# A change to a kernel

A Trainium2 kernel in raw Bass. Each change is traced through the code before it is run; then its result is given, and at the end why.

## The inputs

From the reference program:

~~~python
D_MODEL = 2048
BATCH = 1
SEQ = 256
DEPTH = 1
GDN_HEADS = 8
GDN_HEAD_DIM = 128
GDN_WIDTH = GDN_HEADS * GDN_HEAD_DIM
GDN_CONV = 4
GDN_CHUNK = 64
MOBA_HEADS = 8
MOBA_HEAD_DIM = 128
MOBA_WIDTH = MOBA_HEADS * MOBA_HEAD_DIM
MOBA_BLOCK = 256
MOBA_TOPK = 3
MOBA_QBLOCK = 64
ROPE_THETA = 500000.0
ROPE_DIM = MOBA_HEAD_DIM // 4
D_FF = 5632
FFN_CONV = 3
NORM_EPS = 1e-6
NEG_INF = -1e30
IN_SPLITS = (3 * GDN_WIDTH, GDN_HEADS, GDN_HEADS, GDN_WIDTH, 3 * MOBA_WIDTH, D_MODEL, D_MODEL)
IN_DIM = sum(IN_SPLITS)
DEPTH_2 = 2
D_MIX = D_MODEL
HEAD_DIM = 128
N_HEADS_A = 8
N_HEADS_B = 8
D_A = N_HEADS_A * HEAD_DIM
D_B = N_HEADS_B * HEAD_DIM
IDX_HEADS = 16
IDX_DIM = 64
TOPK_MAX = 256
Q_BLOCK = 128
RET_CHUNK = 128
N_BUCKETS = 32
MAX_EXACT = 16
MAX_DISTANCE = 128
ROPE_BASE = 10000.0
EPS = 1e-6
IN_SIZES = (D_A, HEAD_DIM, HEAD_DIM, D_A, IDX_HEADS * IDX_DIM, IDX_DIM, IDX_HEADS, D_B, D_B, D_B, D_B)
_drawn_inputs = setup_inputs
def setup_inputs(seed=0):
    out = dict(first_inputs(seed))
    for name, value in second_inputs(seed + 1).items():
        if name != "x":
            out[name + "_2"] = value
    return out
def setup_inputs(seed=0):
    import zlib
    import numpy as np
    out = dict(_drawn_inputs(seed))
    spreads = {}
    factors = {'ln1': 4.019,
     'gdn_norm': 7.1,
     'ln2': 3.595,
     'ffn_conv_bias': 6.709,
     'b_mod_2': 2.699,
     'q_norm_gain_2': 8.0,
     'k_norm_gain_2': 8.0,
     'ret_norm_gain_2': 5.429,
     'rel_bias_2': 4.74}
    for name, (base, spread) in spreads.items():
        noise = np.random.default_rng([zlib.crc32(name.encode()), seed]).standard_normal(out[name].shape)
        drawn = base * np.exp(spread * noise) if base else spread * noise
        out[name] = jnp.asarray(drawn.astype(out[name].dtype))
    for name, factor in factors.items():
        out[name] = (out[name] * factor).astype(out[name].dtype)
    return out
~~~

## The kernel

This version passes the check below. Parts that the changes do not touch are left out, as marked.

~~~python
import math
from contextlib import ExitStack
import concourse.bass as bass
from concourse import mybir
import numpy as np
F32 = mybir.dt.float32
BF16 = mybir.dt.bfloat16
F32R = mybir.dt.float32r
I32 = mybir.dt.int32
ALU = mybir.AluOpType
ACT = mybir.ActivationFunctionType
AX = mybir.AxisListType.X
ADD, SUB, MUL, MAX, MIN = ALU.add, ALU.subtract, ALU.mult, ALU.max, ALU.min
D = 2048
S = 256
KT = D // 128
# ... lines 17 to 26 left out
SPL = 128.0
# ... lines 28 to 33 left out
C_INV1, C_INV2, C_SG1, C_SG2, C_THR, NCONST = 928, 929, 930, 931, 932, 936
# ... lines 35 to 72 left out
    for hh in range(8):
# ... lines 74 to 83 left out
        self.sem, self.by, self.n, self.at, self.rehearsal = sem, by, 0, {}, True
    def begin(self):
        self.n, self.rehearsal = 0, False
    def step(self, *event):
        self.n += self.by
        self.at[event] = self.n
        return self.sem, self.by
    def after(self, *event):
        return self.sem, self.at.get(event, 1) if self.rehearsal else self.at[event]
class Slot:
    def __init__(self, at, landed=None, last=10 ** 6):
        self.at, self.landed, self.last, self.users = at, landed, last, []
# ... lines 96 to 98 left out
class Job:
    def __init__(self, kind, *at):
        self.kind, self.at, self.buf, self.hold = kind, at, {}, {}
        self.ps = self.block = self.half = None
    def now(self):
        j = Job(self.kind, *self.at)
        j.buf, j.hold, j.ps, j.block, j.half = dict(self.buf), dict(self.hold), self.ps, self.block, self.half
        return j
def mid(a, n):
    return a.unsqueeze(1).to_broadcast([a.shape[0], n, a.shape[1]])
def rep(a, n):
    return a.unsqueeze(2).to_broadcast([a.shape[0], a.shape[1], n])
# ... lines 111 to 115 left out
        program(nc, t, out, ctx)
PAUSES = {
    "xpose": (2, 1, 1), "setup": (2, 1, 1, 1, 1), "rope": (0, 2, 1), "moba": (1, 1, 1, 4, 2, 1, 1),
    "bd": (0, 3, 1), "convq": (0, 1, 1, 3, 2, 1), "convk": (0, 1, 1, 3, 2, 1), "convv": (0, 1, 1),
    "z": (0, 1), "gdn": (2, 1, 1, 1, 2) + 14 * (1,) + (1, 1, 1, 1, 1, 4, 1, 1), "merge": (0, 0, 1, 1),
# ... lines 121 to 134 stand in the diff
    "bd": ["", "", "+b -b@bd_dve.gcn"],
    "convq": ["", "", "+z", "", "+b", "-b@conv_act.root", "-z@conv_dve.inv"],
    "convv": ["", "", "+z", "-z@conv_dve.silu"],
    "z": ["+s", "-s@z_dve.silu"],
    "gdn": ["", "+a +b -a@gdn_dve.gl -b@gdn_act.br", "", "+a +b -a@gdn_dve.at3 -b@gdn_dve.qk3",
# ... lines 140 to 164 left out
def program(nc, t, out, ctx):
# ... lines 166 to 168 left out
    def signal(name, by=1):
        SG_[name] = Signal(ctx.enter_context(nc.semaphore(name)), by)
        return SG_[name]
# ... lines 172 to 176 left out
    bank = [ctx.enter_context(nc.psum_tensor(f"ps{i}", [128, 512], F32)) for i in range(8)]
    ring, ringr = twice("ring", [128, R1, CH])
    w1 = sb("w1", [128, R2, CH], F32R)
    X, XR = twice("X", [128, 2, D])
    hh, hhi = twice("hh", [128, KT, S])
    hlo = sb("hlo", [128, KT, S], F32R)
    cst = sb("cst", [128, NCONST])
# ... lines 184 to 202 left out
    ident = cst[:, C_ID:C_ID + 128]
# ... lines 204 to 210 left out
    flat2 = lambda v: v.rearrange("p a s -> p (a s)")
    pair = lambda v: v.rearrange("p (h s) -> p h s", h=2)
    ssq, ssf = sm[:, 0:8], sm[:, 352:360]
    rst, rs2 = sm[:, 8:12], sm[:, 360:364]
    eps_c, eps4_c, eps512_c, eps128_c = (sm[:, i:i + 1] for i in (12, 13, 14, 15))
    bd, gd, bet, gcn = two(sm[:, 16:48]), two(sm[:, 48:64]), two(sm[:, 64:80]), two(sm[:, 80:96])
# ... lines 217 to 224 left out
    gsp, shp = sm[:, 464:480], sm[:, 480:496]
    GQ, GK, GV = carve(0, 8, S), carve(2048, 8, S), carve(4096, 8, S)
    MQ, MK, MV = carve(6144, 8, S), carve(8192, 8, S), carve(10240, 2, GW)
# ... lines 228 to 276 left out
    def col(name, i):
        return VT[:, vec[name] + i:vec[name] + i + 1]
    def cols(name, i, n):
        return VT[:, vec[name] + i:vec[name] + i + n]
    in_x = [signal(f"in_x{i}", 16) for i in range(2)]
    in_const, in_vec0, in_vec, in_rows = (signal(f"in_{n}", 16) for n in ("const", "vec0", "vec", "rows"))
    own = [Slot((ring[:, i, :], ringr[:, i, :]), signal(f"in_ring{i}", 16)) for i in range(R1)]
    own_w1 = [Slot(w1[:, i, :]) for i in range(R2)]
    in_gate = [signal(f"in_gate{i}", 16) for i in range(2)]
    in_x2 = [signal(f"in_again{i}", 16) for i in range(2)]
    in_final, in_bias, in_decay, stored = (signal(n, 16) for n in ("in_final_norm", "in_bias", "in_decay", "stored"))
    in_lent = [signal(f"in_lent{i}", 16) for i in range(NLENT)]
    w1_done, w2_done, gemm = signal("w1_done"), signal("w2_done"), signal("gemm_done")
    mod_dve, modend_pe, modend_dve = signal("mod_dve"), signal("modend_pe"), signal("modend_dve")
# ... lines 291 to 297 stand in the diff
    moba_pe, moba_act, moba_dve = (signal(f"moba_{n}") for n in ("pe", "act", "dve"))
    bd_pe, bd_act, bd_dve = (signal(f"bd_{n}") for n in ("pe", "act", "dve"))
    conv_pe, conv_act, conv_dve = (signal(f"conv_{n}") for n in ("pe", "act", "dve"))
    z_act, z_dve = signal("z_act"), signal("z_dve")
    gdn_pe, gdn_act, gdn_dve, gdn_pool = (signal(f"gdn_{n}") for n in ("pe", "act", "dve", "pool"))
    gb_act, yb_dve = signal("gb_act"), signal("yb_dve")
    merge_act, merge_dve, merge_pool = (signal(f"merge_{n}") for n in ("act", "dve", "pool"))
    resid_dve, half_dve, down_dve = signal("resid_dve"), signal("half_dve"), signal("down_dve")
    up_act, up_dve, up_pool = (signal(f"up_{n}") for n in ("act", "dve", "pool"))
# ... lines 307 to 318 left out
    chunks, blocks, steps = [], [], []
    def add(w, c0, n, kt, orient, x, kind, at, need=None, dup=False, fresh=False, k0=0):
# ... lines 321 to 329 left out
    short, queue = [], []
# ... lines 331 to 335 left out
    norm_now, mod_uses, modends = [0], [], []
    def event(text, job):
        s, ev = text.split(".")
        return SG_[s], (ev, *job.at)
# ... lines 340 to 345 stand in the diff
            if seg == 0:
                return [("+", "s"), ("+", "b"), ("-", "s", [(norm_pe, ("bc", n))])]
            u = [("+", f"s{2 * seg - 2}")] if seg <= 8 else [("-", "b", [(norm_dve, ("s", n, 14))])]
            return u + ([("-", f"s{2 * seg - 4}", [(lo, ("lo", n, 2 * seg - 4))])] if seg > 1 else [])
        kinds = USES.get(job.kind, ())
        u = []
        for part in (kinds[seg] if seg < len(kinds) else "").split():
            name, _, given = part[1:].partition("@")
            u.append((part[0], name, [event(g, job) for g in given.split("&")] if given else None))
        return u
    def phase(job, seg):
        for sign, name, *given in uses_of(job, seg):
            pool = free_stages if name[0] in "sz" else free_banks
            if sign == "+":
                take(job, name, pool)
            else:
                pool.append((job.buf[name], given[0]))
        steps.append(("phase", job.now(), seg))
    def inline(kind, *at):
        job = Job(kind, *at)
        for seg in range(len(PAUSES.get(kind, ())) + 1):
            phase(job, seg)
    def enqueue(q, jobs, seg=0):
        q.append([[(j, s, (PAUSES[j.kind] + (0,))[s]) for j in jobs
                   for s in range(seg, len(PAUSES[j.kind]) + (j is jobs[-1]))], 0])
    def step_jobs():
        for q, n in ((short, len(short)), (queue, 2)):
            for line in q[:n]:
# ... lines 374 to 376 left out
                if line[0]:
                    job, seg, pause = line[0].pop(0)
# ... lines 379 to 386 left out
        kind, b, k, m = chunks[j]
# ... lines 388 to 401 left out
    def next_split():
        j = at_split[0]
        while j < len(chunks) and chunks[j][0] == "mod":
            j += 1
        while w1_free and w1_free[0][0].last < j:
            w1_free.pop(0)
        return j if w1_free and j < at_send[0] else None
    def ensure(j):
        while at_split[0] <= min(j, len(chunks) - 1):
# ... lines 411 to 418 stand in the diff
            s, after = raw_free.pop(0)
            j = at_send[0]
            if s.last < j:
                continue
# ... lines 423 to 427 left out
        kind, b, k, m = chunks[j]
# ... lines 429 to 449 left out
    def norm(meanwhile=()):
        for line in xlines:
            while line[0]:
                phase(*line[0].pop(0)[:2])
        xlines.clear()
        job = Job("norm", norm_now[0])
        for seg in range(10):
            phase(job, seg)
            if 2 * seg - 2 in meanwhile:
                ensure(meanwhile[2 * seg - 2])
        norm_now[0] += 1
    def evacuate(b):
        kind, at = b["kind"], b["at"]
# ... lines 463 to 477 left out
        for hf, job in enumerate(jobs):
# ... lines 479 to 493 left out
        if kind in ("resid", "down") or (kind == "oevac" and at[0] == 0):
# ... lines 495 to 506 left out
    def run_block(n, b, j):
# ... lines 508 to 510 left out
        b["clear"] = emptied[n % 2]
        while True:
            kind, cb, k0, m = chunks[j]
            if kind == "mod":
                ring_free(j)
# ... lines 516 to 522 stand in the diff
            ring_free(j)
            j += 1
            if k0 + m == b["kt"]:
                break
            step_jobs()
        emptied[n % 2] = evacuate(b)
        step_jobs()
# ... lines 530 to 551 stand in the diff
        add(W1, 4112 + 512 * blk, 512, KT, "CM", "h0", "rope", ("mq", blk), None if blk else [first_norm], fresh=not blk)
        add(W1, 5136 + 512 * blk, 512, KT, "CM", "h0", "rope", ("mk", blk))
        add(W1, 6160 + 512 * blk, 512, KT, "TM", "h0", "mv", (blk,))
    add(W1, 3072, 16, KT, "TM", "h0", "bd", (), [launch(*[Job("moba", hp) for hp in range(4)])])
    def qkv(blk):
        for kind, c0 in (("q", 0), ("k", 1024), ("v", 2048)):
            add(W1, c0 + 512 * blk, 512, KT, "CM", "h0", "conv", (kind, blk))
# ... lines 559 to 673 left out
    for at, c in puts:
        by.setdefault(at, []).append(c)
    chunks[:] = [x for i, c in enumerate(chunks) for x in (*by.get(i, ()), c)]
    for kind, b, k, m in chunks:
# ... lines 678 to 680 left out
    at = 0
    for n, b in enumerate(blocks):
        at = run_block(n, b, at)
    finish_jobs()
    def hold(e, J, *names):
        for name in names:
            for s, ev in J.hold[name]:
                e.wait_ge(*s.after(*ev))
    def st(J, name):
        return stg_buf[J.buf[name]]
    def pb(J, name):
        return bank[J.buf[name]]
    def normed(n):
        return norm_dve.after("lo", n, KT - 2)
    def x_ready(n, i, j):
        if n == 0:
            return in_x[i].after("x")
        return (resid_dve.after("x", i, j), down_dve.after("g", i, j), o_dve.after("x", 0, i, j))[n - 1]
# ... lines 699 to 719 left out
        kind, b, k, m = chunks[j]
# ... lines 721 to 754 left out
    def sync_program(e):
# ... lines 756 to 762 left out
        def loads(J, seg):
            e.dma_start(alog, t["gdn_a_log"].rearrange("a h -> (a h)").partition_broadcast(128)).then_inc(*in_rows.step("alog"))
            e.dma_start(dtb, t["gdn_dt_bias"].rearrange("a h -> (a h)").partition_broadcast(128)).then_inc(*in_rows.step("dtb"))
            e.dma_start(levf, t["cst"][:, C_LEV:NLOAD].rearrange("p (l n) -> p l n", l=7)).then_inc(*in_rows.step("lev"))
            e.dma_start(pos_i, t["positions"].rearrange("a s -> (a s)").partition_broadcast(128)).then_inc(*in_rows.step("all"))
# ... lines 768 to 770 left out
        def send(j):
# ... lines 772 to 776 left out
            c0 = b["c0"]
            for s, ev in held[j]:
                e.wait_ge(*s.after(*ev))
            if b["dup"]:
                h = n // 2
                e.dma_start(dst[:, :, 0:h], src[:, :, c0:c0 + h]).then_inc(*landed.step("half", j))
                e.dma_start(dst[:, :, h:n], src[:, :, c0:c0 + h]).then_inc(*landed.step("w", j))
            else:
                e.dma_start(dst, src[:, :, c0:c0 + n]).then_inc(*landed.step("w", j))
# ... lines 786 to 802 left out
        def bias(J, seg):
            if seg == 0:
# ... lines 805 to 815 left out
                in_bias.at[("all",)] = in_bias.n
        def oevac(J, seg):
            L, i, blk = J.at
            if L == 1:
                e.wait_ge(*o_dve.after("x", 1, i, blk))
# ... lines 821 to 831 stand in the diff
                send(*a)
            elif what == "phase" and a[0].kind in parts:
                parts[a[0].kind](*a)
        e.wait_ge(*stored.after(1, 3))
    def tensor_program(e):
        def fp(o, l, x, start=True, stop=True):
            return mm(e, o, l, x, start, stop)
# ... lines 839 to 865 left out
        def vt_block(J, name, k):
            n = min(128, VROWS - 128 * k)
            hold(e, J, name)
            e.transpose(pb(J, name)[:, 0:n], vst[0:n, k, :], ident[0:n, 0:n]).then_inc(*vt_pe.step(k))
        def vt(J, seg):
            e.wait_ge(*in_const.after("cst"))
            e.wait_ge(*in_vec0.after("all"))
            vt_block(J, "b", 0)
        def setup(J, seg):
            if seg == 1:
                e.wait_ge(*in_vec.after("all"))
# ... lines 877 to 883 left out
        def x_transposed(J, seg):
            n, j = J.at
            if seg in (1, 2):
                name, k = "ab"[seg - 1], 4 * j + 2 * (seg - 1)
                b = pb(J, name)
                hold(e, J, name)
                for i in range(2):
                    if seg == 1:
                        e.wait_ge(*x_ready(n, i, j))
                    for kk in range(2):
                        q = e.transpose(b[:, 256 * kk + 128 * i:256 * kk + 128 * i + 128],
                                        X[:, i, 128 * (k + kk):128 * (k + kk) + 128], ident)
                q.then_inc(*xpose_pe.step(f"t{seg - 1}", n, j))
        def norm(J, seg):
            n, = J.at
            if seg == 0:
                hold(e, J, "b")
                e.wait_ge(*norm_dve.after("dg", n, 1))
# ... lines 902 to 907 stand in the diff
                hold(e, J, "b")
                e.wait_ge(*rope_act.after("copy", name, hp))
                fp(pb(J, "b")[0:32, :], cst[0:32, C_PERM:C_PERM + 32], st(J, "s")[0:32, :]).then_inc(*rope_pe.step("swap", name, hp))
        def attend(J, L0, L1, sig, need):
# ... lines 912 to 920 left out
        def moba(J, seg):
# ... lines 922 to 946 left out
        def bd_job(J, seg):
# ... lines 948 to 951 left out
        def conv(J, seg):
            if seg == 4 and J.at[0] != "v":
                hold(e, J, "b")
                e.wait_ge(*conv_act.after("sq", *J.at))
# ... lines 956 to 1142 left out
        def modend(J, seg):
            if seg == 1:
# ... lines 1145 to 1147 left out
                if blk < 4:
                    for j in range(8):
                        q = fp(pb(J, "b")[:, j:j + 1], macc[:, 128 * j:128 * j + 128], ones[:, 0:1])
                else:
                    fp(pb(J, "b")[:, :], ones, macc[:, 0:512])
# ... lines 1153 to 1160 stand in the diff
            if what == "gemm":
                gemm_part(*a)
            elif what == "phase" and a[0].kind in parts:
                parts[a[0].kind](*a)
    def scalar_program(e):
        def copy(o, i, scale=1.0):
            return e.activation(o, i, ACT.Copy, scale=scale)
        def fn(o, i, f, bias=None, scale=1.0, acc=None):
# ... lines 1169 to 1172 left out
        def split(j):
# ... lines 1174 to 1178 left out
            copy(wslot[j].at[:, 0:n], slot[j].at[0][:, 0:n], scale=SPL).then_inc(*w1_done.step(j))
        def first(o, x):
            return copy(o, x, scale=1.0 / (SPL + 1.0))
        def block_over(J):
            e.wait_ge(*gemm.after(*J.block["end"]))
        def squares(J, seg):
            n, i, j = J.at
            dst = ssf if n == 4 else ssq
            hold(e, J, "s")
            e.wait_ge(*(down_dve.after("x", i, j) if n == 2 else down_dve.after("g", i, j) if n == 4 else x_ready(n, i, j)))
            fn(st(J, "s"), X[:, i, 512 * j:512 * j + 512], ACT.Square,
               acc=dst[:, 4 * i + j:4 * i + j + 1]).then_inc(*sumsq.step("sq", n, i, j))
        def ahead(J, seg):
            e.wait_ge(*eps_set.after("all"))
# ... lines 1193 to 1197 left out
        def vt(J, seg):
            vt_block(J, "b", 0).then_inc(*vt_act.step("copy", 0))
        def rope_table(dve, mine):
            return
        def setup(J, seg):
# ... lines 1203 to 1210 left out
            if seg == 4:
                e.wait_ge(*in_rows.after("all"))
                copy(lev[:, :, :], levf).then_inc(*setup_act.step("lev"))
                e.wait_ge(*setup_act.after("vt5"))
                fn(gsc, cols("c", 0, 16), ACT.Tanh, scale=0.5).then_inc(*setup_act.step("tanh"))
# ... lines 1216 to 1220 left out
        def rope2(J, seg):
            if seg == 1:
                e.wait_ge(*rope2_dve.after("r"))
                fn(cs[:, 1, :], ROPE2W[3], ACT.Sin).then_inc(*rope2_act.step("sin"))
                e.wait_ge(*rope2_dve.after("a"))
                fn(cs[:, 0, :], ROPE2W[1], ACT.Sin).then_inc(*rope2_act.step("cos"))
# ... lines 1227 to 1234 stand in the diff
                fn(rs2[:, 0:2], rs2[:, 0:2], ACT.Sqrt, bias=eps_c, scale=1.0 / D).then_inc(*rstd_act.step("rootf", n))
        def x_transposed(J, seg):
            n, j = J.at
            if seg in (1, 2):
                k = 4 * j + 2 * (seg - 1)
                e.wait_ge(*xpose_pe.after(f"t{seg - 1}", n, j))
                copy(flat2(hh[:, k:k + 2, :]), pb(J, "ab"[seg - 1])[:, :]).then_inc(*xpose_act.step(f"c{seg - 1}", n, j))
        def norm(J, seg):
            n, = J.at
            if 1 <= seg <= 8:
                k = 2 * seg - 2
                s_ = st(J, f"s{k}")
                e.wait_ge(*norm_dve.after("s", n, k))
                if n < 2:
                    first(flat2(hhi[:, k:k + 2, :]), s_).then_inc(*norm_act.step("hi", n, k))
                else:
                    for kk in range(2):
                        c = k + kk
                        fn(hhi[:, c, :], s_[:, 256 * kk:256 * kk + 256], ACT.Identity, bias=shp[:, c:c + 1], scale=gsp[:, c:c + 1])
# ... lines 1254 to 1259 stand in the diff
                block_over(J)
                copy(st(J, "s"), J.ps[J.half][:, :]).then_inc(*rope_act.step("copy", *J.at))
        def mv(J, seg):
            blk, = J.at
# ... lines 1264 to 1279 left out
        def moba(J, seg):
# ... lines 1281 to 1287 left out
            if seg == 4:
                e.wait_ge(*moba_pe.after("pt", hp))
                copy(PT0, pair(pb(J, "c")[:, :])).then_inc(*moba_act.step("pt0", hp))
                copy(PT1, pair(pb(J, "d")[:, 0:256])).then_inc(*moba_act.step("pt1", hp))
            if seg == 5:
# ... lines 1293 to 1296 left out
                first(YBw[0][hp], st(J, "s")).then_inc(*moba_act.step("hi", hp))
        def bd_evac(J, seg):
            if seg == 0:
                block_over(J)
                copy(bd[:, 0, :], J.ps[0][:, 0:16])
                copy(bd[:, 1, :], J.ps[1][:, 0:16]).then_inc(*bd_act.step("copy1"))
            if seg == 1:
                e.wait_ge(*bd_act.after("copy1"))
                fn(bet, bd[:, :, 0:8], ACT.Tanh, scale=0.5).then_inc(*bd_act.step("tanh"))
                e.wait_ge(*bd_dve.after("abs"))
                fn(tB, tB, ACT.Exp, scale=-1.0).then_inc(*bd_act.step("exp"))
# ... lines 1308 to 1310 left out
            if seg == 2:
                e.wait_ge(*bd_dve.after("gcn"))
                fn(eg, gcn, ACT.Exp, scale=-1.0).then_inc(*bd_act.step("eg"))
        def conv(J, seg):
# ... lines 1315 to 1323 left out
            if seg == 2:
                d = {"q": GQ, "k": GK, "v": GV}[kind][:, 2 * hp:2 * hp + 2, :]
                hold(e, J, "z")
                e.wait_ge(*conv_dve.after("conv", *J.at))
                fn(st(J, "z"), flat2(d), ACT.Tanh, scale=0.5).then_inc(*conv_act.step("tanh", *J.at))
# ... lines 1329 to 1332 left out
            if seg == 5 and kind != "v":
                e.wait_ge(*conv_pe.after("sum", *J.at))
                fn(st(J, "z")[:, 0:4], pb(J, "b")[:, 0:4], ACT.Sqrt, bias=eps512_c if kind == "q" else eps4_c,
                   scale=128.0 if kind == "q" else 1.0).then_inc(*conv_act.step("root", *J.at))
# ... lines 1337 to 1450 left out
        def bias(J, seg):
            if seg > 0 and seg % 3 == 0:
                i = seg // 3 - 1
                qt, kb = ((0, 0), (1, 0), (1, 1))[i // 4]
                dst, c0 = B0 if qt == 0 else B1, 128 * kb + 8 * (i % 4)
# ... lines 1456 to 1491 left out
        def qn(J, seg):
            L, hp = J.at
            if seg == 0:
# ... lines 1495 to 1497 left out
                copy(flat2(QA[:, 2 * hp:2 * hp + 2, :]), J.ps[J.half][:, :], scale=col("qn", L)).then_inc(*qn_act.step("copy", L, hp))
            if seg == 3:
                e.wait_ge(*qn_pe.after("sum", L, hp))
                fn(st(J, "s")[:, 0:4], pb(J, "b")[:, 0:4], ACT.Sqrt, bias=eps128_c, scale=128.0).then_inc(*qn_act.step("root", L, hp))
        def sparse(J, seg):
# ... lines 1503 to 1508 left out
            if seg == 4:
                e.wait_ge(*sp_pe.after("pt", L, hp))
                copy(PT0, pair(pb(J, "c")[:, :])).then_inc(*sp_act.step("pt0", L, hp))
                copy(PT1, pair(pb(J, "d")[:, 0:256])).then_inc(*sp_act.step("pt1", L, hp))
            if seg == 5:
                e.wait_ge(*sp_pe.after("pv", L, hp))
                copy(flat2(YAF[:, 2 * hp:2 * hp + 2, :]), pb(J, "f")[:, :]).then_inc(*sp_act.step("out", L, hp))
# ... lines 1516 to 1521 left out
        def retain(J, seg):
# ... lines 1523 to 1533 left out
            if seg == 3:
                mean, var, rs = (ret_sm[hp][:, 4 * i:4 * i + 4] for i in range(3))
                e.wait_ge(*ret_act.after("var", L, hp))
                fn(rs, var, ACT.Sqrt, bias=eps_c, scale=1.0 / 128).then_inc(*ret_act.step("root", L, hp))
# ... lines 1538 to 1542 left out
        def glu(J, seg):
            L, ab, hp = J.at
            if seg == 0:
                hold(e, J, "z")
                block_over(J)
                fn(st(J, "z"), J.ps[J.half][:, :], ACT.Tanh, scale=0.5).then_inc(*glu_act.step("tanh", *J.at))
            if seg == 2:
                e.wait_ge(*glu_pool.after("y", *J.at))
# ... lines 1551 to 1558 stand in the diff
        for what, *a in steps:
            if what == "split":
                split(*a)
            elif what == "phase" and a[0].kind in parts:
                parts[a[0].kind](*a)
    def vector_program(e):
        def tt(o, a, b, op):
            return e.tensor_tensor(o, a, b, op)
        def ts(o, a, s1, op0, s2=None, op1=None):
            if op1 is None:
                return e.tensor_scalar(o, a, s1, None, op0)
            return e.tensor_scalar(o, a, s1, s2, op0, op1)
        def stt(o, a, s, b, op0, op1):
            return e.scalar_tensor_tensor(o, a, s, b, op0, op1)
        def red(o, a, op):
            return e.tensor_reduce(o, a, AX, op)
        def split(j):
# ... lines 1576 to 1578 left out
            stt(rounded[:, 0:n], raw[:, 0:n], SPL + 1.0, wslot[j].at[:, 0:n], MUL, SUB).then_inc(*w2_done.step(j))
        def second(o, x, x1):
            return stt(o, x1, -SPL, x, MUL, ADD)
        def mod_part(j):
# ... lines 1583 to 1587 left out
            for kk in range(m):
                k = k0 + kk
                if k == 0:
# ... lines 1591 to 1593 left out
                    ts(a, w[:, 0, :], c2[:, 0:1], MUL).then_inc(*mod_dve.step("k", L, blk, k))
                else:
                    e.wait_ge(*mod_dve.after("k", L, blk, k - 1))
                    stt(a, w[:, kk, :], c2[:, k:k + 1], a, MUL, ADD).then_inc(*mod_dve.step("k", L, blk, k))
        def modend(J, seg):
# ... lines 1599 to 1610 left out
        def rope_table(sig, act_sig, posint, inv, sgn, work):
# ... lines 1612 to 1614 left out
            ts(a, posf, inv, MUL).then_inc(*sig.step("a0"))
            e.wait_ge(*sig.after("a0"))
            ts(n_, a, 1.0 / (2 * math.pi), MUL, 12582912.0, ADD).then_inc(*sig.step("n0"))
            e.wait_ge(*sig.after("n0"))
            ts(n_, n_, 12582912.0, SUB).then_inc(*sig.step("t0"))
            for i, c in enumerate(TWO_PI):
                e.wait_ge(*sig.after(f"t{i}"))
                stt(r_, n_, -c, r_ if i else a, MUL, ADD).then_inc(*sig.step(f"t{i + 1}"))
            e.wait_ge(*sig.after("t4"))
            ts(r_, r_, math.pi, MIN, -math.pi, MAX).then_inc(*sig.step("r"))
            e.wait_ge(*sig.after("r"))
            ts(a, r_, math.pi / 2, ADD).then_inc(*sig.step("a1"))
            e.wait_ge(*sig.after("a1"))
            ts(n_, a, math.pi, ALU.is_gt, -2 * math.pi, MUL).then_inc(*sig.step("n1"))
# ... lines 1629 to 1631 left out
            ts(a, a, math.pi, MIN, -math.pi, MAX).then_inc(*sig.step("a"))
            e.wait_ge(*act_sig.after("sin"))
            ts(cs[:, 1, :], cs[:, 1, :], sgn, MUL).then_inc(*sig.step("sin"))
        def setup(J, seg):
            if seg == 4:
                e.wait_ge(*setup_act.after("tanh"))
                stt(c2, gsc, 1.0, cols("c", 0, 16), ADD, MUL).then_inc(*setup_dve.step("c2a"))
                e.wait_ge(*setup_dve.after("c2a"))
                ts(c2, c2, 0.5, MUL).then_inc(*setup_dve.step("c2"))
            if seg == 5:
                e.wait_ge(*in_rows.after("all"))
                rope_table(setup_dve, setup_act, pos_i, cst[:, C_INV1:C_INV1 + 1], cst[:, C_SG1:C_SG1 + 1], ROPE1W)
        def rope2(J, seg):
            if seg == 1:
# ... lines 1646 to 1654 stand in the diff
            if n == 2:
                red(rs2[:, 0:2], two(ssf), ADD).then_inc(*rstd_dve.step("f0", n))
                e.wait_ge(*rstd_dve.after("f0", n))
                tt(rs2[:, 0:2], rs2[:, 0:2], rst[:, 2:4], MUL).then_inc(*rstd_dve.step("f1", n))
                e.wait_ge(*rstd_dve.after("f1", n))
                tt(rs2[:, 0:2], rs2[:, 0:2], rst[:, 2:4], MUL).then_inc(*rstd_dve.step("f2", n))
                e.wait_ge(*rstd_act.after("rootf", n))
                e.reciprocal(rs2[:, 2:4], rs2[:, 0:2]).then_inc(*rstd_dve.step("finv", n))
                e.wait_ge(*rstd_dve.after("finv", n))
                e.tensor_copy(rs2[:, 0:2], rst[:, 2:4]).then_inc(*rstd_dve.step("old", n))
                e.wait_ge(*rstd_dve.after("old", n))
                tt(rst[:, 2:4], rst[:, 2:4], rs2[:, 2:4], MUL).then_inc(*rstd_dve.step("both", n))
            if n >= 2:
                L = n - 2
                e.wait_ge(*modend_dve.after("out", L, 3))
                stt(gsc, modcm[:, L, 16:32], 1.0, cols("ng", 16 * L, 16), ADD, MUL).then_inc(*rstd_dve.step("gain0", n))
                e.wait_ge(*rstd_dve.after("gain0", n))
# ... lines 1672 to 1689 stand in the diff
                k = 2 * seg - 2
                s_ = st(J, f"s{k}")
# ... lines 1692 to 1704 stand in the diff
            if seg > 1:
                k = 2 * seg - 4
                e.wait_ge(*norm_act.after("hi", n, k))
                second(flat2(hlo[:, k:k + 2, :]), st(J, f"s{k}"), flat2(hhi[:, k:k + 2, :])).then_inc(*norm_dve.step("lo", n, k))
        def rope(J, seg):
# ... lines 1710 to 1712 left out
            d, s_ = (MQ if name == "mq" else MK)[:, 2 * hp:2 * hp + 2, :], st(J, "s")
            if seg == 1:
# ... lines 1715 to 1717 left out
                tt(d, pair(s_), mid(cs[:, 0, :], 2), MUL).then_inc(*rope_dve.step("cos", name, hp))
            if seg == 2:
# ... lines 1720 to 1722 left out
                tt(z, pair(pb(J, "b")[0:32, :]), mid(cs[0:32, 1, :], 2), MUL).then_inc(*rope_dve.step("sin", name, hp))
                e.wait_ge(*rope_dve.after("sin", name, hp))
                tt(d[0:32, :, :], d[0:32, :, :], z, ADD).then_inc(*rope_dve.step("sum", name, hp))
        def softmax(seg, L0, L1, mcol, rcol, sig, exp_done, scale, at, bias):
            if seg == 0:
                red(mcol[:, 0:2], L0, MAX).then_inc(*sig.step("max0", *at))
                red(mcol[:, 2:4], L1, MAX).then_inc(*sig.step("max1", *at))
                e.wait_ge(*sig.after("max1", *at))
                ts(mcol, mcol, -scale, MUL).then_inc(*sig.step("neg", *at))
# ... lines 1732 to 1734 left out
        def moba(J, seg):
# ... lines 1736 to 1738 left out
            if seg == 0:
# ... lines 1740 to 1742 left out
                tt(L0, pair(pb(J, "a")[:, 0:256]), mid(causal0, 2), ADD).then_inc(*moba_dve.step("m0", hp))
                tt(L1, pair(pb(J, "b")[:, :]), mid(causal, 2), ADD).then_inc(*moba_dve.step("m1", hp))
# ... lines 1745 to 1749 left out
            if seg == 6:
                e.wait_ge(*moba_act.after("hi", hp))
                second(YBw[1][hp], st(J, "s"), YBw[0][hp]).then_inc(*moba_dve.step("lo", hp))
        def bd_job(J, seg):
            if seg == 1:
                e.wait_ge(*bd_act.after("tanh"))
                ts(bet, bet, 1.0, ADD, 0.5, MUL).then_inc(*bd_dve.step("bet"))
                e.wait_ge(*in_rows.after("all"))
                tt(tA, bd[:, :, 8:16], mid(dtb, 2), ADD).then_inc(*bd_dve.step("z"))
                e.wait_ge(*bd_dve.after("z"))
                ts(tB, tA, -1.0, MUL).then_inc(*bd_dve.step("neg"))
# ... lines 1761 to 1763 left out
                ts(tA, tA, 0.0, MAX).then_inc(*bd_dve.step("pos"))
# ... lines 1765 to 1768 left out
                stt(gd, tA, -1.0, mid(alog, 2), MUL, MUL).then_inc(*bd_dve.step("g"))
            if seg == 2:
                e.wait_ge(*bd_pe.after("sum"))
                ts(gcn, two(pb(J, "b")[:, 0:16]), -1.0, MUL).then_inc(*bd_dve.step("gcn"))
                e.wait_ge(*bd_act.after("eg"))
                tt(beg, bet[:, 1, :], eg[:, 1, :], MUL).then_inc(*bd_dve.step("beg"))
        def conv(J, seg):
# ... lines 1776 to 1890 left out
        def merge(J, seg):
            blk, hf = J.at
            if seg == 1:
                s_ = st(J, "s")
# ... lines 1895 to 1901 left out
        def resid(J, seg):
            i, blk = J.at
            xs = X[:, i, 512 * blk:512 * blk + 512]
# ... lines 1905 to 1907 left out
        def half(J, seg):
            i, blk, part = J.at
            xs = X[:, i, 512 * blk:512 * blk + 512]
# ... lines 1911 to 1914 left out
        def down(J, seg):
            i, blk = J.at
            xs = X[:, i, 512 * blk:512 * blk + 512]
# ... lines 1918 to 1966 left out
        def scalex(J, seg):
            if seg < 8:
                i, j = seg // 4, seg % 4
                xs = X[:, i, 512 * j:512 * j + 512]
# ... lines 1971 to 2048 left out
        def rot(J, seg):
            L, name, hp = J.at
            if seg == 1:
# ... lines 2052 to 2060 left out
                tt(d, pair(J.ps[J.half][:, :]), mid(cs[:, 0, :], 2), MUL).then_inc(*rot_dve.step("m", *J.at))
        def retain(J, seg):
# ... lines 2063 to 2066 left out
            s_, t_ = st(J, "s"), st(J, "z")
            mean, var, rs = (ret_sm[hp][:, 4 * i:4 * i + 4] for i in range(3))
            sv = s_.rearrange("p (u d) -> p u d", u=4)
            if seg == 0:
# ... lines 2071 to 2073 left out
                tt(pair(s_), pair(pb(J, "a")[:, :]), DM[:, h0:h0 + 2, 0:256], MUL).then_inc(*ret_dve.step("s0", L, hp))
                tt(pair(t_[:, 0:256]), pair(pb(J, "b")[:, 0:256]), DM[:, h0:h0 + 2, 0:128], MUL).then_inc(*ret_dve.step("s1", L, hp))
            if seg == 2:
                e.wait_ge(*ret_act.after("out", L, hp))
                ts(mean, mean, -1.0 / 128, MUL).then_inc(*ret_dve.step("mean", L, hp))
                e.wait_ge(*ret_dve.after("mean", L, hp))
                tt(sv, sv, rep(mean, 128), ADD).then_inc(*ret_dve.step("x", L, hp))
            if seg == 4:
# ... lines 2082 to 2084 left out
                tt(sv, sv, rep(var, 128), MUL).then_inc(*ret_dve.step("y", L, hp))
        def glu(J, seg):
            L, ab, hp = J.at
            if seg == 0:
                z = st(J, "z")
                e.wait_ge(*glu_act.after("tanh", *J.at))
                stt(z, z, 1.0, J.ps[J.half][:, :], ADD, MUL).then_inc(*glu_dve.step("silu", *J.at))
            if seg == 3:
                e.wait_ge(*glu_act.after("hi", *J.at))
                second(Y2w[ab][1][hp], st(J, "z"), Y2w[ab][0][hp]).then_inc(*glu_dve.step("lo", *J.at))
        def oevac(J, seg):
            L, i, blk = J.at
            xs, s_ = X[:, i, 512 * blk:512 * blk + 512], st(J, "s")
            hold(e, J, "s")
            e.wait_ge(*gemm.after(*J.block["end"]))
            e.wait_ge(*modend_dve.after("out", L, 4 + blk // 2))
            stt(s_, J.ps[i][:, :], 0.5, GB[:, 512 * blk:512 * blk + 512], MUL, MUL).then_inc(*o_dve.step("e", L, i, blk))
            e.wait_ge(*o_dve.after("e", L, i, blk))
            tt(xs, xs, s_, ADD).then_inc(*o_dve.step("x", L, i, blk))
# ... lines 2104 to 2110 stand in the diff
                 "retain": retain, "glu": glu, "oevac": oevac}
        for what, *a in steps:
            if what == "split":
                split(*a)
            elif what == "mod":
                mod_part(*a)
            elif what == "phase" and a[0].kind in parts:
                parts[a[0].kind](*a)
    def pool_program(e):
        def tt(o, a, b, op):
            return e.tensor_tensor(o, a, b, op)
        def gdn(J, seg):
            bt, = J.at
            G = Gdn(bt)
            if seg == 3:
                e.wait_ge(*gdn_dve.after("at3", bt))
                e.wait_ge(*gdn_act.after("br", bt))
                tt(flat2(G.AT), flat2(G.AT), flat2(G.PP), MUL).then_inc(*gdn_pool.step("at", bt))
# ... lines 2129 to 2133 left out
            if seg == 5 or (seg % 2 == 1 and 7 <= seg <= 15):
# ... lines 2135 to 2137 left out
                e.memset(flat2(G.PP), 0.0).then_inc(*gdn_pool.step(f"zero{l}", bt))
# ... lines 2139 to 2142 left out
        def merge(J, seg):
            blk, hf = J.at
            if seg == 1:
                s_, k = st(J, "s"), 4 * blk + 2 * hf
                e.wait_ge(*merge_dve.after("gate", blk, hf))
                e.wait_ge(*yb_dve.after(f"y{hf}", blk))
                tt(s_, s_, flat2(GBT[:, k:k + 2, :]), ADD).then_inc(*merge_pool.step("sum", blk, hf))
        def up(J, seg):
            val, j, hf = J.at
            if seg == 1 and val:
                z = st(J, "z")
                e.wait_ge(*up_dve.after("conv", *J.at))
                e.wait_ge(*up_dve.after("silu", 0, j, hf))
                tt(z, z, flat2(SG[:, 2 * hf:2 * hf + 2, :]), MUL).then_inc(*up_pool.step("mul", *J.at))
        def bias(J, seg):
# ... lines 2158 to 2161 left out
            if seg % 3 == 1 and seg < 37:
# ... lines 2163 to 2166 left out
                tt(REL, mid(PQR[:, 128 * qt:128 * qt + 128], 8),
                   rep(PKC[:, 32 * kb + 8 * jh:32 * kb + 8 * jh + 8], 128), ADD).then_inc(*bias_pool.step(f"rel{i}"))
        def indexer(J, seg):
            L, = J.at
            if 1 <= seg <= 7:
# ... lines 2172 to 2175 left out
                tt(a0, a0, pair(st(J, "s")[:, 0:256]), ADD).then_inc(*idx_pool.step(f"g0{seg}", L))
                tt(a1, a1, pair(st(J, "z")), ADD).then_inc(*idx_pool.step(f"g1{seg}", L))
        def kn(J, seg):
            if seg == 1:
                s_, z = st(J, "s")[:, 0:256], st(J, "z")[:, 0:256]
# ... lines 2181 to 2200 left out
        def glu(J, seg):
            L, ab, hp = J.at
# ... lines 2203 to 2207 left out
        parts = {"gdn": gdn, "merge": merge, "upv": up,
# ... lines 2209 to 2212 left out
    for engine in (sync_program, tensor_program, scalar_program, vector_program, pool_program):
# ... lines 2214 to 2254 left out
~~~

## The check

Each version is built for the chip and then run in the instruction-level simulator with its race detector on. The run must end, and the outputs must be finite and agree with the reference within bounds. A version can fail by a data race, a semaphore race, a deadlock, NaN or inf, wrong values, a read of memory that it has not written, or a refusal by the build. The simulator fills memory that was never written with NaN and refuses most reads of bytes that still belong to an earlier tile.

## Change 1, to the kernel above

~~~diff
--- before.py
+++ after.py
@@ -121,14 +121,15 @@
     "upg": (0, 1, 1), "upv": (0, 1, 1), "bias": (6,) + 12 * (2, 3, 1), "rope2": (12, 1), "modend": (3,),
     "scalex": 8 * (1,), "indexer": 13 * (1,), "kn": (0, 3, 2, 1), "qn": (0, 1, 2, 1),
     "sparse": (1, 1, 1, 4, 2, 1), "rot": (0, 1), "retain": (2, 2, 2, 1, 3, 1, 1), "glu": (0, 1, 1),
+    "first": 9 * (1,),
 }
 USES = {
     "sumsq": ["+s -s@sumsq.sq"],
+    "sumsqd": ["+s -s@rstd_dve.q"],
     "vt": ["+b -b@vt_act.copy"],
     "setup": ["", "+a -a@setup_act.vt1 +b -b@setup_act.vt2", "+a -a@setup_act.vt3 +b -b@setup_act.vt4",
               "+a -a@setup_act.vt5"],
     "xpose": ["", "+a -a@xpose_act.c0", "+b -b@xpose_act.c1"],
-    "xpose0": ["", "+a -a@xpose_dve.c0", "+b -b@xpose_dve.c1"],
     "rope": ["+s", "", "+b +z -b@rope_dve.sin -s@rope_dve.cos&rope_pe.swap -z@rope_dve.sum"],
     "moba": ["+a +b -a@moba_dve.m0 -b@moba_dve.m1", "", "", "+s", "-s@moba_pe.pt +c +d -c@moba_act.pt0 -d@moba_act.pt1",
              "+f -f@moba_act.out +s", "-s@moba_dve.lo"],
@@ -291,7 +292,7 @@
     eps_set, sumsq, vt_pe, vt_act = signal("eps_set"), signal("sumsq"), signal("vt_pe"), signal("vt_act")
     rstd_dve, rstd_act = signal("rstd_dve"), signal("rstd_act")
     norm_pe, norm_dve, norm_act = (signal(f"norm_{n}") for n in ("pe", "dve", "act"))
-    xpose_pe, xpose_act, xpose_dve = (signal(f"xpose_{n}") for n in ("pe", "act", "dve"))
+    xpose_pe, xpose_act = (signal(f"xpose_{n}") for n in ("pe", "act"))
     setup_pe, setup_act, setup_dve = (signal(f"setup_{n}") for n in ("pe", "act", "dve"))
     rope_pe, rope_act, rope_dve = (signal(f"rope_{n}") for n in ("pe", "act", "dve"))
     mv_act = signal("mv_act")
@@ -340,6 +341,14 @@
     def take(job, name, pool):
         job.buf[name], job.hold[name] = pool.pop(0)
     def uses_of(job, seg):
+        if job.kind == "first":
+            if seg == 0:
+                return [("+", "s")]
+            k, u = 2 * seg - 2, []
+            if seg <= 8:
+                u = [("+", f"b{k}"), ("+", f"s{k}"), ("-", f"b{k}", [(norm_dve, ("s", 0, k))])]
+            return u + ([("-", f"s{k - 2}", [(norm_dve, ("lo", 0, k - 2))])] if seg > 1 else
+                        []) + ([("-", "s", [(norm_pe, ("x", 0, 14))])] if seg == 9 else [])
         if job.kind == "norm":
             n, = job.at
             lo = norm_dve
@@ -411,8 +420,8 @@
             assert next_split() is not None
             split_chunk(at_split[0])
             at_split[0] += 1
-    def look_ahead():
-        while next_split() is not None:
+    def look_ahead(most):
+        while next_split() is not None and next_split() <= most:
             ensure(next_split())
     def send_all():
         while at_send[0] < len(chunks) and raw_free:
@@ -516,7 +525,7 @@
                 j += 1
                 continue
             assert cb is b
-            look_ahead()
+            look_ahead(j + 2 if b is blocks[0] else len(chunks))
             assert at_split[0] > j
             steps.append(("gemm", j))
             b["end"] = (j,)
@@ -530,22 +539,26 @@
         return j
     W1 = t["w_in"][0]
     def first_norm():
+        inline("ahead")
         for i in range(2):
-            for j in range(4):
+            for j in range(4 - 2 * i):
                 inline("sumsq", 0, i, j)
+        for j in (2, 3):
+            inline("sumsqd", 0, 1, j)
         inline("vt", 0)
-        for j in range(4):
-            job = Job("xpose0", 0, j)
-            phase(job, 1)
-            phase(job, 2)
-            if j == 1:
-                inline("rstd", 0)
+        inline("rstd", 0)
         inline("loads")
-        norm({0: 0, 2: 1, 6: 2, 8: 3, 12: 4})
+        job = Job("first", 0)
+        for seg in range(4):
+            phase(job, seg)
+            if seg in (1, 2):
+                ensure(seg - 1)
+        norm_now[0] += 1
+        enqueue(short, [job], 4)
         enqueue(short, [Job("setup")])
         for i in range(4):
             lend(f"X{i}", (flat2(X), flat2(XR)), CH * i, "raw" if i else "w1", b_gb[i],
-                 [(xpose_pe, ("t1", 0, 3)), (sumsq, ("sq", 0, 1, 3))])
+                 [(norm_pe, ("x", 0, 14)), (sumsq, ("sq", 0, 1, 1)), (rstd_dve, ("q", 0, 1, 3))])
     def launch(*jobs):
         return lambda: [enqueue(queue, [j]) for j in jobs]
     for blk in range(2):
@@ -821,11 +834,10 @@
                 e.dma_start(out[0, 128 * i:128 * i + 128, 512 * blk:512 * blk + 512],
                             X[:, i, 512 * blk:512 * blk + 512]).then_inc(*stored.step(i, blk))
         e.dma_start(X[:, 0, :], t["x"][0, 0:128, :]).then_inc(*in_x[0].step("x"))
-        e.dma_start(cst[:, :], t["cst"][:, 0:NCONST]).then_inc(*in_const.step("cst"))
         for name, src in list(zip(vec, vecs))[:3]:
             load_vec(vec[name], src, in_vec0, name)
         in_vec0.at[("all",)] = in_vec0.n
-        e.dma_start(X[:, 1, :], t["x"][0, 128:256, :]).then_inc(*in_x[1].step("x"))
+        e.dma_start(cst[:, :], t["cst"][:, 0:NCONST]).then_inc(*in_const.step("cst"))
         parts = {"loads": loads, "final": final, "decay": decay_mask, "gate": gate, "bias": bias, "oevac": oevac}
         for what, *a in steps:
             if what == "send":
@@ -902,6 +914,17 @@
                 for i in range(2):
                     q = fp(pb(J, "b")[:, 128 * i:128 * i + 128], ones, st(J, "s")[:, 128 * i:128 * i + 128])
                 q.then_inc(*norm_pe.step("bc", n))
+        def first_norm(J, seg):
+            if 1 <= seg <= 8:
+                k = 2 * seg - 2
+                b = pb(J, f"b{k}")
+                hold(e, J, f"b{k}")
+                e.wait_ge(*norm_dve.after("dg", 0, 1))
+                for kk in range(2):
+                    for i in range(2):
+                        q = fp(b[:, 256 * kk + 128 * i:256 * kk + 128 * i + 128],
+                               X[:, i, 128 * (k + kk):128 * (k + kk) + 128], st(J, "s")[:, 128 * i:128 * i + 128])
+                q.then_inc(*norm_pe.step("x", 0, k))
         def rope(J, seg):
             name, hp = J.at
             if seg == 2:
@@ -1153,8 +1176,8 @@
                     hold(e, J, "c")
                     q = fp(pb(J, "c")[:, :], ones, macc[:, 512:1024])
                 q.then_inc(*modend_pe.step("sum", L, blk))
-        parts = {"vt": vt, "setup": setup, "xpose": x_transposed, "xpose0": x_transposed, "norm": norm, "rope": rope,
-                 "moba": moba, "bd": bd_job,
+        parts = {"vt": vt, "setup": setup, "xpose": x_transposed, "first": first_norm, "norm": norm,
+                 "rope": rope, "moba": moba, "bd": bd_job,
                  "convq": conv, "convk": conv, "gdn": gdn, "bias": bias, "indexer": indexer, "kn": kn, "qn": qn,
                  "sparse": sparse, "retain": retain, "modend": modend}
         for what, *a in steps:
@@ -1227,8 +1250,6 @@
         def rstd(J, seg):
             n, = J.at
             e.wait_ge(*rstd_dve.after("sum", n))
-            if n == 0:
-                e.wait_ge(*eps_set.after("all"))
             fn(rst[:, 0:2], rst[:, 0:2], ACT.Sqrt, bias=eps_c, scale=1.0 / D).then_inc(*rstd_act.step("root", n))
             if n == 2:
                 e.wait_ge(*rstd_dve.after("f2", n))
@@ -1254,6 +1275,11 @@
                         q = fn(s_[:, 256 * kk:256 * kk + 256], s_[:, 256 * kk:256 * kk + 256], ACT.Identity,
                                bias=modcm[:, n - 2, c:c + 1], scale=gsc[:, c:c + 1])
                     q.then_inc(*norm_act.step("hi", n, k))
+        def first_norm(J, seg):
+            if 1 <= seg <= 8:
+                k = 2 * seg - 2
+                e.wait_ge(*norm_dve.after("s", 0, k))
+                first(flat2(hhi[:, k:k + 2, :]), st(J, f"s{k}")).then_inc(*norm_act.step("hi", 0, k))
         def rope(J, seg):
             if seg == 0:
                 hold(e, J, "s")
@@ -1551,8 +1577,9 @@
                 if ab == "a":
                     e.wait_ge(*ret_pe.after("sv", L, 1))
                 first(Y2w[ab][0][hp], st(J, "z")).then_inc(*glu_act.step("hi", *J.at))
+        e.dma_start(X[:, 1, :], t["x"][0, 128:256, :]).then_inc(*in_x[1].step("x"))
         parts = {"sumsq": squares, "ahead": ahead, "vt": vt, "setup": setup, "rope2": rope2, "rstd": rstd,
-                 "xpose": x_transposed, "norm": norm, "rope": rope, "mv": mv, "moba": moba, "bd": bd_evac, "convq": conv,
+                 "xpose": x_transposed, "first": first_norm, "norm": norm, "rope": rope, "mv": mv, "moba": moba, "bd": bd_evac, "convq": conv,
                  "convk": conv, "convv": conv, "z": z_evac, "gdn": gdn, "gb": gb, "merge": merge, "upg": up, "upv": up,
                  "bias": bias, "ki": ki, "wi": wi_evac, "qi": qi, "va": va, "vb": vb, "kn": kn, "qn": qn,
                  "sparse": sparse, "rot": rot, "retain": retain, "glu": glu}
@@ -1646,9 +1673,19 @@
                 e.wait_ge(*in_bias.after("all"))
                 e.wait_ge(*normed(1))
                 rope_table(rope2_dve, rope2_act, PQR, cst[:, C_INV2:C_INV2 + 1], cst[:, C_SG2:C_SG2 + 1], ROPE2W)
+        def squares(J, seg):
+            n, i, j = J.at
+            s_, xs = st(J, "s"), X[:, i, 512 * j:512 * j + 512]
+            hold(e, J, "s")
+            e.wait_ge(*x_ready(n, i, j))
+            tt(s_, xs, xs, MUL).then_inc(*rstd_dve.step("x", *J.at))
+            e.wait_ge(*rstd_dve.after("x", *J.at))
+            red(ssq[:, 4 * i + j:4 * i + j + 1], s_, ADD).then_inc(*rstd_dve.step("q", *J.at))
         def rstd(J, seg):
             n, = J.at
-            e.wait_ge(*sumsq.after("sq", 4 if n == 2 else n, 1, 3))
+            if n == 0:
+                e.wait_ge(*rstd_dve.after("q", 0, 1, 3))
+            e.wait_ge(*sumsq.after("sq", 4 if n == 2 else n, 1, 3 if n else 1))
             red(rst[:, 0:2], two(ssq), ADD).then_inc(*rstd_dve.step("sum", n))
             e.wait_ge(*rstd_act.after("root", n))
             e.reciprocal(rst[:, 2:4], rst[:, 0:2]).then_inc(*rstd_dve.step("inv", n))
@@ -1672,18 +1709,26 @@
                 ts(gsp, gsc, 1.0 / (SPL + 1.0), MUL)
                 ts(shp, modcm[:, L, 0:16], 1.0 / (SPL + 1.0), MUL).then_inc(*rstd_dve.step("gain", n))
             e.wait_ge(*rstd_dve.after("gain" if n >= 2 else "inv", n))
-        def x_transposed(J, seg):
-            n, j = J.at
-            if seg in (1, 2):
-                k = 4 * j + 2 * (seg - 1)
-                e.wait_ge(*xpose_pe.after(f"t{seg - 1}", n, j))
-                e.tensor_copy(flat2(hh[:, k:k + 2, :]), pb(J, "ab"[seg - 1])[:, :]).then_inc(*xpose_dve.step(f"c{seg - 1}", n, j))
+        def first_norm(J, seg):
+            if seg == 0:
+                hold(e, J, "s")
+                e.wait_ge(*in_const.after("cst"))
+                for i in range(2):
+                    ts(st(J, "s")[:, 128 * i:128 * i + 128], ident, rst[:, 2 + i:3 + i], MUL).then_inc(*norm_dve.step("dg", 0, i))
+                e.wait_ge(*vt_act.after("copy", 0))
+            if 1 <= seg <= 8:
+                k = 2 * seg - 2
+                hold(e, J, f"s{k}")
+                e.wait_ge(*norm_pe.after("x", 0, k))
+                tt(pair(st(J, f"s{k}")), pair(pb(J, f"b{k}")[:, :]), rep(cols("ln1", k, 2), 256), MUL).then_inc(*norm_dve.step("s", 0, k))
+            if seg > 1:
+                k = 2 * seg - 4
+                e.wait_ge(*norm_act.after("hi", 0, k))
+                second(flat2(hlo[:, k:k + 2, :]), st(J, f"s{k}"), flat2(hhi[:, k:k + 2, :])).then_inc(*norm_dve.step("lo", 0, k))
         def norm(J, seg):
             n, = J.at
             if seg == 0:
                 hold(e, J, "s")
-                if n == 0:
-                    e.wait_ge(*in_const.after("cst"))
                 for i in range(2):
                     ts(st(J, "s")[:, 128 * i:128 * i + 128], ident, rst[:, 2 + i:3 + i], MUL).then_inc(*norm_dve.step("dg", n, i))
             if 1 <= seg <= 8:
@@ -1692,13 +1737,11 @@
                 hold(e, J, f"s{k}")
                 if k == 0:
                     e.wait_ge(*norm_pe.after("bc", n))
-                    if n == 0:
-                        e.wait_ge(*vt_act.after("copy", 0))
-                e.wait_ge(*(xpose_act if n else xpose_dve).after(f"c{k % 4 // 2}", n, k // 4))
+                e.wait_ge(*xpose_act.after(f"c{k % 4 // 2}", n, k // 4))
                 bc = pb(J, "b")[:, 0:256]
                 if n < 2:
                     for kk in range(2):
-                        q = stt(s_[:, 256 * kk:256 * kk + 256], hh[:, k + kk, :], col(("ln1", "ln2")[n], k + kk), bc, MUL, MUL)
+                        q = stt(s_[:, 256 * kk:256 * kk + 256], hh[:, k + kk, :], col("ln2", k + kk), bc, MUL, MUL)
                 else:
                     q = tt(pair(s_), hh[:, k:k + 2, :], mid(bc, 2), MUL)
                 q.then_inc(*norm_dve.step("s", n, k))
@@ -2104,7 +2147,8 @@
         for i, v in enumerate((EPS, 4 * EPS, 512 * EPS, 128 * EPS)):
             q = e.memset(sm[:, 12 + i:13 + i], v)
         q.then_inc(*eps_set.step("all"))
-        parts = {"modend": modend, "setup": setup, "rope2": rope2, "rstd": rstd, "xpose0": x_transposed, "norm": norm,
+        parts = {"modend": modend, "setup": setup, "rope2": rope2, "rstd": rstd, "sumsqd": squares, "first": first_norm,
+                 "norm": norm,
                  "rope": rope, "moba": moba, "bd": bd_job, "convq": conv, "convk": conv, "convv": conv, "z": z_silu,
                  "gdn": gdn, "yb": yb, "merge": merge, "resid": resid, "half": half, "down": down, "upg": up, "upv": up, "bias": bias,
                  "scalex": scalex, "indexer": indexer, "kn": kn, "qn": qn, "sparse": sparse, "rot": rot,
~~~

### Trace

1. The hunks in order.
   - PAUSES gains `"first": 9 * (1,)`. USES gains `sumsqd` and loses `xpose0`. The signal `xpose_dve` is dropped.
   - `uses_of` gets a `first` branch: stage `s`, then one bank `b{k}` and one stage `s{k}` per pair of k tiles.
   - `look_ahead(most)` is bounded, and block 0 passes `j + 2`.
   - `first_norm` puts `ahead` first, six squares on ACT, two on DVE, and `first` segments 0-3 inline. Segments 4-9 are queued. The X slots are lent with new events.
   - Sync loads vectors before `cst`. X[:,1] moves to the ACT queue.
   - PE, ACT and DVE gain `first_norm`. DVE gains `squares`. The n == 0 branches of the norm go.

2. Sum of squares. ACT does i=0, j=0..3 and i=1, j=0,1. DVE does i=1, j=2,3. That is eight columns of `ssq`, each written once. DVE squares into the stage, steps `"x"`, waits for it, then reduces and steps `"q"`. Could `red(rst[:, 0:2], two(ssq), ADD)` read a column early? It waits on `rstd_dve.after("q", 0, 1, 3)` and, for n=0, on `sumsq.after("sq", 0, 1, 1)`. Both are last in one engine's count, so every column is in. For n=2 the old pair `4, 1, 3` survives; for n=1 it is `1, 1, 3`.

3. The eps wait. ACT `rstd` loses `eps_set`, and its bias is `eps_c`. `ahead` is now emitted first, and on ACT it starts with `e.wait_ge(*eps_set.after("all"))`. DVE writes the four memsets before its steps, so the later Sqrt is behind that wait. The body of `ahead` beyond its wait is left out.

4. DMA moves. X[:,1] is issued on ACT with `in_x[1].step("x")`, 16 on a semaphore whose shown stepping is this one DMA. The Trainium skill's DMA page puts plain loads from ACT on HWDGE, so the issuer is legal. Readers: ACT and DVE squares use `x_ready(0, 1, j)`, which is `in_x[1]`. The signal table is filled in a rehearsal, so stepping it in another program is harmless. `cst` keeps its own semaphore; PE `vt` and the DVE diagonal both wait on it.

5. The fused product. PE takes X[:, i, 128 columns] as stationary and diag(rstd) as moving: out[m, n] = X[n, m] * rst[n], the scaled transpose. For k=0, kk=0,1 and i=0,1 fill columns 0-127, 128-255, 256-383, 384-511, one 2 KiB bank. Each is a single start-and-stop group. Does a later `start` spoil earlier columns? The skill's PSUM page says the first flag clears bits, not data, and nothing accumulates here. It closes.
   Is X landed when PE reads it? PE waits `("dg", 0, 1)`; DVE writes that after `inv`, after all squares, whose engines waited for both X loads. The chain is complete.

6. The scaling. `rep(cols("ln1", k, 2), 256)` is [128, 2, 256], against `pair` of the bank, also [128, 2, 256]; column kk scales tile k+kk. One operand is PSUM and the other SBUF, which is legal. VT column data is covered by `vt_act.after("copy", 0)` in segment 0, the same wait that guarded `ln1` before. ACT writes `hhi` with `first`, and DVE forms `lo` after `("hi", 0, k)`. Stage `s{k}` is released on `lo`, which follows the ACT read; the bank is released on `s`. `hh` for n=0 is no longer filled; `hhi` is its twin and is written directly.

7. Pool use over the segments. Segment 0 takes `s`. Segment 1 takes b0, s0. Segment 4 takes b6, s6 and frees b6 on `s`, s4 on `lo`. Segment 9 frees s14 on `lo` and `s` on `("x", 0, 14)`. At most three stages are out, and a bank is returned within its phase. Names begin with `b` or `s`, so `phase` picks the right pools.

8. Deadlock of gemm against the queued segments. X is 4096 words wide and lent in four CH pieces, so CH is at most 1024 and a 512-wide chunk holds at most two k tiles: eight chunks. Taking a pause of 1 as one segment per `step_jobs`, gemm j is preceded by segments up to 3 + j.
   - Gemm 0 needs `lo` 0, from DVE segment 2: inline.
   - Gemm 3 needs `lo` 6, segment 5; segments through 6 are issued.
   - Gemm 7 needs `lo` 14, segment 9, issued after gemm 5.
   PE segment j + 1 also precedes gemm j each time. No cycle here.

9. Deadlock through lent X. X0 becomes a split destination waiting on `("x", 0, 14)`, PE segment 8, issued after gemm 4. Could a split into X0 stand on ACT or DVE before something that segment 8 needs? The old code ensured chunks 0-4 before lending, so at least five `w1` slots exist. The first chunk that can take X0 is 5, split just before gemm 3. By then DVE and ACT have segments through 6.
   - Gemm 3 needs segment 5, and gemm 4 needs `lo` 8, segment 6: issued ahead of that split.
   - PE segment 8 needs only `dg` and its bank. If four banks are free: vt A, x0 B, x2 C, x4 D, x6 A, x8 B, x10 C, setup segment 1 D and A, x12 B, setup segment 2 C and D, x14 A. That A was freed by `setup_act.vt2`, issued after gemm 2 and so before the split.
   The bound `j + 2` is what keeps this open; the unbounded look-ahead could have put such a split before segment 4. The sizes R1 and R2 are left out.

10. Raw pieces X1-X3. Their sends on sync wait for the same event. Splits before gemm 4 reach chunk 6 only; even if one of these waited on X, PE segment 8 does not depend on it, by step 9. The lending events cover every reader of X: PE's `x` 14, ACT's last square and DVE's last square.

11. Stale names. `xpose0` and `xpose_dve` vanish from every printed part. `norm_now[0] += 1` keeps the next norm at n=1, so `col("ln2", ...)` and plain `xpose_act` are right. Left-out uses cannot be judged.

12. Weighing. No race, wrong index or unwritten read was found. The riskiest new access is the split into lent X0 while segments of `first` are still queued; `look_ahead(j + 2 if b is blocks[0] else len(chunks))`, with the event `("x", 0, 14)`, closes it. The forecast is a pass, with a deadlock over slot counts as the remaining risk.

Verdict before the run: it passes the check (chance of passing: 80 in 100).

### Result

The version passed the check. It also gave the right result on a Trainium2 chip.

## Why change 1 passed

A near version failed with a data race:

~~~text
PsumBankConflict: PSUM bank conflict (core 0): Activation READ(ps5) and the earlier DVE READ(ps5) both use PSUM bank 5, partitions 0-31, and nothing orders them: the earlier instruction is DVE instruction #14 and engine Activation is only synchronized with DVE instructions through #13.
Prior Instruction I-20391 : DVE TensorTensor wait:S[norm_pe]>=1 out=[dt.float32@stg_set+1024:[[3584, 128], [1, 512]]] in=[dt.float32@ps5_set:[[512, 128], [1, 512]], dt.float32@VT_set:[[648, 128], [1, 2], [0, 256]]] op=AluOpType.mult  update:S[norm_dve]++1
[cut]
~~~

From that version to this one:

~~~diff
--- before.py
+++ after.py
@@ -347,5 +347,5 @@
             k, u = 2 * seg - 2, []
             if seg <= 8:
-                u = [("+", f"b{k}"), ("+", f"s{k}"), ("-", f"b{k}", [(norm_dve, ("s", 0, k)), (norm_act, ("hi", 0, k))])]
+                u = [("+", f"b{k}"), ("+", f"s{k}"), ("-", f"b{k}", [(norm_dve, ("s", 0, k))])]
             return u + ([("-", f"s{k - 2}", [(norm_dve, ("lo", 0, k - 2))])] if seg > 1 else
                         []) + ([("-", "s", [(norm_pe, ("x", 0, 14))])] if seg == 9 else [])
@@ -1279,10 +1279,6 @@
             if 1 <= seg <= 8:
                 k = 2 * seg - 2
-                e.wait_ge(*norm_pe.after("x", 0, k))
-                if k == 0:
-                    e.wait_ge(*norm_dve.after("gain", 0))
-                for kk in range(2):
-                    q = copy(hhi[:, k + kk, :], pb(J, f"b{k}")[:, 256 * kk:256 * kk + 256], scale=gsp[:, k + kk:k + kk + 1])
-                q.then_inc(*norm_act.step("hi", 0, k))
+                e.wait_ge(*norm_dve.after("s", 0, k))
+                first(flat2(hhi[:, k:k + 2, :]), st(J, f"s{k}")).then_inc(*norm_act.step("hi", 0, k))
         def rope(J, seg):
             if seg == 0:
@@ -1721,5 +1717,4 @@
                     ts(st(J, "s")[:, 128 * i:128 * i + 128], ident, rst[:, 2 + i:3 + i], MUL).then_inc(*norm_dve.step("dg", 0, i))
                 e.wait_ge(*vt_act.after("copy", 0))
-                ts(gsp, cols("ln1", 0, 16), 1.0 / (SPL + 1.0), MUL).then_inc(*norm_dve.step("gain", 0))
             if 1 <= seg <= 8:
                 k = 2 * seg - 2
~~~

The easiest place to break is each bank `b{k}` of the fused product. PE writes it, and DVE reads it in `tt(pair(st(J, f"s{k}")), pair(pb(J, f"b{k}")[:, :]), ...)`. ACT must produce `hhi` from the same values. In this version ACT first runs `e.wait_ge(*norm_dve.after("s", 0, k))` and then reads `st(J, f"s{k}")`, an SBUF stage. DVE is therefore the bank's only reader, and the stage is complete before ACT reads it. Releasing the bank on `("s", 0, k)` is then enough.

The near version had ACT wait on `norm_pe.after("x", 0, k)` and, for `k == 0`, on `("gain", 0)`, then copy from `pb(J, f"b{k}")`. DVE waits on the same `norm_pe` event, so nothing kept the two reads apart. The message names exactly this: Activation READ(ps5) against DVE READ(ps5), from I-20391, which waits `S[norm_pe]>=1`. Activation was synchronized with DVE only through #13, and the read is #14.

The deciding rule is in the Trainium skill's PSUM page: two engines may not access one bank and quadrant at once, two reads included. The message agrees with it. The lent X slots are a separate risk; the run completed with them.

The trace in hindsight. The forecast was right. Step 6 came nearest: it has ACT write `hhi` with `first` and frees the bank on `s`. It never quoted ACT's wait on `("s", 0, k)` or asked whether ACT and DVE could both read the bank. Step 12 ranked the split into lent X0 as the riskiest access, so the near version's risk stayed unnamed. Step 3 left the body of `ahead` open. Steps 8 and 9 rested on left-out lines: the pause rule in `step_jobs`, R1 and R2, and an assumed four free banks. Step 11 left unprinted uses of the dropped names open. The pass settles that this build does not deadlock or miss a name; it does not confirm the assumed bank walk.

To carry over. When a change makes matmul output in PSUM feed both ScalarE and VectorE, check that one engine's read waits for the other's, or that only one reads the bank. A shared wait on the matmul does not separate two reads.
